# Two modulated layers: recurrent mixing, then local and context attention, with feed-forward

A Trainium2 kernel in Tile, and a series of changes to it. Each change is traced through the code, then its result is given.

The kernel is written as Python generators that `emit` interleaves by the cost each has yielded against its planned total. `setup` builds constants, `layer0_mix` runs projections, the chunked recurrence and readouts for layer 0, and `latents` runs feed-forward, attention and output for the rest. Most projections split operands into a high and a low part and take three matmuls in `mm3`, accumulating in PSUM. The modulation vectors `modT` come from `adas`, which streams weight tiles in on the sync queue, multiplies them into one PSUM tile, copies it to `md` and turns it with four small matmuls. Order comes from data dependencies and from tile slots: a tile is written only when a slot of its tag is free, and tiles of one tag are first written in code order.

## The inputs

The reference program's inputs, by name, type and shape:

~~~text
x: float32 [1, 512, 1024]
c: float32 [1, 1024]
ctx: float32 [1, 256, 1024]
c_ctx: float32 [1024]
ada_w: float32 [2, 1024, 6144]
ada_b: float32 [2, 6144]
ln_g: float32 [2, 2, 1024]
ln_b: float32 [2, 2, 1024]
ffn_w1: float32 [2, 1024, 2816]
ffn_w3: float32 [2, 1024, 2816]
ffn_w2: float32 [2, 2816, 1024]
ev_w_in: float32 [1, 1024, 2944]
ev_shift_mu: float32 [1, 2, 2688]
ev_w0: float32 [1, 2, 768]
ev_w2: float32 [1, 2, 64, 768]
ev_a0: float32 [1, 2, 768]
ev_a2: float32 [1, 2, 64, 768]
ev_g2: float32 [1, 128, 768]
ev_k_k: float32 [1, 768]
ev_k_a: float32 [1, 768]
ev_r_k: float32 [1, 12, 64]
ev_lnx_g: float32 [1, 768]
ev_lnx_b: float32 [1, 768]
ev_pool_w: float32 [1, 4, 64, 64]
ev_pool_scale: float32 [1, 256]
ev_w_out: float32 [1, 1024, 1024]
od_w_in: float32 [1, 1024, 3072]
od_rpb: float32 [1, 16, 15, 31]
od_w_out: float32 [1, 1024, 1024]
~~~

## The kernel

This version passes the check below. Parts that the changes do not touch are left out, as marked.

~~~python
from contextlib import ExitStack, contextmanager, nullcontext
from itertools import islice
from types import SimpleNamespace
import numpy as np
import concourse.bass as bass
import concourse.tile as tile
from concourse import mybir
F32 = mybir.dt.float32
F32R = mybir.dt.float32r
AF = mybir.ActivationFunctionType
ALU = mybir.AluOpType
AX = mybir.AxisListType
PSUM = bass.MemoryType.PSUM
P = 128
NX_, NT_, NS_, NAR_, NA1_, NR_, NY_ = 2, 5, 4, 1, 4, 3, 4
ND_, NK_, NBK_, NGO_, NAW_ = 6, 3, 2, 3, 4
ADA0 = 12
POOL_LO = 1
SETS = 9 * "0123"
STAGES = (
    "cl", "c0", "c1 C0", "c2 C1", "cp", "c3 C2 p9", "c4 C3 p9", "m4", "c5 C4 p9", "free", "m4", "C5 p9 ll", "s14 p18 a11 l0", "s14 p27 a18 l1 L0 l2", "s14 q27 a11 L1 l3 L2", "l4 L3 l5 L4 lp", "gend", "L5", "end",
)
CBG, CAHEAD, CEV, LBG, LAHEAD, LEV_ = 1, 8, 1, 0, 0, 9
CWR_, CWL_ = 3, 3
LATL, KEYL = 9, 0
REST = 1
POOL_S = 0
LEV = dict(c=1, C=2, p=0, s=0, q=1, m=4, a=5, l=5, L=5, X=2)
MIX = (0, 1, 2, 3, 6, 7, 4, 5)
D = 1024
KD = 8
TL, TC = 512, 256
T = TL + TC
NC = T // 64
FF = 22
NP = 6
ALPHA = 4.0 ** 0.25
LN_EPS = 1e-6
GN_EPS = 64e-5
DEC = float(np.exp(-0.5)) * 0.5
V_MU0, V_MU1, V_W0, V_A0, V_KK, V_KA, V_RK, V_LG, V_LB, V_PS, V_AB, V_C = 0, 21, 42, 54, 66, 72, 78, 84, 90, 96, 98, 194
V_NG, V_NB = 210, 242
V_N = 274
C_ID, C_BO, C_BO2, C_SEL, C_KS, C_A12, C_AI, C_MU, C_N = 0, 128, 256, 258, 260, 516, 644, 708, 712
def pieces():
    return ((0, TC, 1), (TC, TL, 0))
def strided(t, dims, offset=0):
    return bass.AP(t.tensor, t.offset + offset, [t.ap[0], *dims])
def chained(*gens):
    for g in gens:
        yield from g
class Kernel:
    def __init__(self, ctx, tc, a, out):
        self.ctx, self.tc, self.nc, self.a, self.out = ctx, tc, tc.nc, a, out
        self.now = 0
        self.ps = {}
        self.const = ctx.enter_context(tc.tile_pool(name="const", bufs=1))
        self.wp = ctx.enter_context(tc.tile_pool(name="wp", bufs=2))
    @contextmanager
    def level(self, level):
        tc, old = self.tc, self.now
        tc.cur_priority += (level - old) * 1000000
        self.now = level
        yield
        tc.cur_priority -= (level - old) * 1000000
        self.now = old
    def bank(self, tag, shape=None):
        t = self.ps[tag].tile([P, 512], F32, name=tag, tag=tag, bufs=self.banks[tag])
        if shape is None:
            return t
        n = int(np.prod(shape))
        names = "abcd"[: len(shape)]
        return t[:, :n].rearrange(
            "p (%s) -> p %s" % (" ".join(names), " ".join(names)), **dict(zip(names, shape))
        )
    def split(self, raw, shape, tag="w", bufs=2, pool=None):
        pool = pool or self.split_pool
        hi = pool.tile(shape, F32R, name=tag + "hi", tag=tag + "hi", bufs=bufs)
        lo = pool.tile(shape, F32R, name=tag + "lo", tag=tag + "lo", bufs=bufs)
        self.nc.scalar.copy(out=hi, in_=raw)
        (self.nc.gpsimd if POOL_LO else self.nc.vector).tensor_tensor(out=lo, in0=raw, in1=hi, op=ALU.subtract)
        return hi, lo
    def weight(self, src, shape):
        raw = self.wp.tile(shape, F32, name="wraw", tag="wraw", bufs=3)
        self.nc.sync.dma_start(out=raw, in_=src)
        return self.split(raw, shape, bufs=2)
    def mm3(self, ps, l, r, first, last, after=None):
        (lh, ll), (rh, rl) = l, r
        mm = self.nc.tensor.matmul
        with self.tc.issue_after(after.ins) if after else nullcontext():
            mm(ps, lhsT=lh, rhs=rh, start=first, stop=False)
        mm(ps, lhsT=lh, rhs=rl, start=False, stop=False)
        self.last = mm(ps, lhsT=ll, rhs=rh, start=False, stop=last)
    def setup(self):
        nc, a = self.nc, self.a
        vec = self.const.tile([P, V_N], F32, name="vec")
        nc.sync.dma_start(out=vec, in_=a.vec)
        cst = self.const.tile([P, C_N], F32, name="cst")
# ... lines 99 to 101 left out
        nh = self.const.tile([P, 16], F32, name="nh")
        nc.vector.memset(nh, -0.5)
        self.nhalf = nh
        self.zero = self.const.tile([P, 256], mybir.dt.bfloat16, name="zero")
        nc.vector.memset(self.zero, 0.0)
        cs = self.const.tile([P, KD, 32], F32, name="cs")
        nc.vector.memset(cs, 0.0)
        cv = vec[:, V_C:V_C + 16].rearrange("p (k i) -> p k i", i=2)
        th = self.const.tile([P, KD, 2], F32, name="th")
        nc.scalar.activation(out=th, in_=cv, func=AF.Tanh, scale=0.5)
        nc.vector.tensor_scalar(out=th, in0=th, scalar1=0.5, scalar2=0.5, op0=ALU.mult, op1=ALU.add)
        nc.vector.tensor_tensor(out=cs[:, :, 0:2], in0=cv, in1=th, op=ALU.mult)
        self.cs = cs
        self.modT = self.const.tile([P, 2, 48, 2], F32, name="modT")
        for i in range(2):
            ab = vec[:, V_AB + 48 * i:V_AB + 48 * i + 48].rearrange("p (w n) -> p w n", n=8)[:, 1::3]
            nc.vector.tensor_scalar(out=ab, in0=ab, scalar1=1.0, scalar2=None, op0=ALU.add)
        om = self.const.tile([P, 21], F32, name="om")
        nc.vector.tensor_tensor(out=om, in0=vec[:, V_MU0:V_MU0 + 21], in1=vec[:, V_MU1:V_MU1 + 21], op=ALU.add)
        nc.vector.tensor_scalar(out=om, in0=om, scalar1=-1.0, scalar2=1.0, op0=ALU.mult, op1=ALU.add)
        self.om = om
        hw = self.const.tile([P, 24], F32, name="hw")
        nc.vector.tensor_scalar(out=hw, in0=vec[:, V_W0:V_W0 + 24], scalar1=0.5, scalar2=None, op0=ALU.mult)
        self.hw0, self.ha0 = hw[:, 0:12], hw[:, 12:24]
        hk = self.const.tile([P, 12], F32, name="hk")
        nc.vector.tensor_scalar(out=hk[:, 0:6], in0=vec[:, V_KA:V_KA + 6], scalar1=0.5, scalar2=None, op0=ALU.mult)
        nc.vector.tensor_scalar(out=hk[:, 6:12], in0=hk[:, 0:6], scalar1=-1.0, scalar2=1.0, op0=ALU.mult, op1=ALU.add)
        self.hka, self.oka = hk[:, 0:6], hk[:, 6:12]
        self.norm_constants()
    def ada_loads(self, groups, new, half):
        for layer, g in groups:
            src = self.a.ada_w[layer, g]
            for part in ([slice(256 * i, 256 * i + 256) for i in range(2)] if half else [slice(0, 512)]):
                step = 2 if half else 1
                for k in range(0, KD, step):
                    w = new()
                    wv = w.rearrange("p (k c) -> p k c", k=step)
                    self.nc.sync.dma_start(out=wv, in_=src[:, k:k + step, part])
                    yield wv
    def adas(self, groups, bank, new, ahead, out, half=False):
        nc = self.nc
        loads = self.ada_loads(groups, new, half)
        ready = [next(loads) for _ in range(ahead)]
        count, step = (2, 2) if half else (4, 1)
        for layer, g in groups:
            ps = bank()
            for part in ([slice(256 * i, 256 * i + 256) for i in range(2)] if half else [slice(0, 512)]):
                for k in range(0, KD, 4):
                    while len(ready) < count:
                        ready.append(next(loads))
                    w = [ready.pop(0) for _ in range(count)]
                    first = None
                    for q in (3, 2, 1, 0):
                        with self.tc.issue_after(first.ins) if first else nullcontext():
                            mm = nc.tensor.matmul(
                                ps[32 * q:32 * q + 32, part], lhsT=self.cs[:, k + q, :], rhs=w[q // step][:, q % step, :],
                                start=k == 0, stop=k > 0, tile_position=(0, 32 * q),
                            )
                        first = first or mm
                    if k == 0 or part.stop < 512:
                        ready.extend(islice(loads, ahead - len(ready)))
                    yield 2 if half else 4
            md = out()
            nc.scalar.copy(out=md, in_=ps)
            pt = bank()[:, 0:8].rearrange("p (n i) -> p n i", i=2)
            for n in range(4):
                nc.tensor.matmul(
                    pt[:, n], lhsT=md[:, 128 * n:128 * n + 128], rhs=self.cst[:, C_SEL:C_SEL + 2], start=True, stop=True
                )
            bias = self.vec[:, V_AB + 48 * layer + 4 * g:V_AB + 48 * layer + 4 * g + 4]
            nc.vector.tensor_tensor(
                out=self.modT[:, layer, 4 * g:4 * g + 4, :], in0=pt, in1=bias.unsqueeze(2).broadcast_to([P, 4, 2]), op=ALU.add
            )
            ready.extend(islice(loads, ahead - len(ready)))
            yield 1
    def mod(self, layer, which, k, stream):
        return self.modT[:, layer, which * 8 + k, stream:stream + 1]
    def modulate(self, h, st, pools):
        nc, a = self.nc, self.a
        off, n, _ = pieces()[1 - st]
        nk, parts = KD // len(pools), []
        h[1 - st] = lambda k: tuple(x[:, k % nk, :] for x in parts[k // nk])
        for k in range(KD):
            if k % nk == 0:
                parts.append([pools[k // nk]().tile([P, nk, n], F32R, name=s) for s in ("hhi", "hlo")])
            xt = self.go("xt", n)
            nc.scalar.dma_start(out=xt, in_=a.xT[:, k, off:off + n])
            nc.vector.tensor_scalar(
                out=xt, in0=xt, scalar1=self.mod(0, 1, k, st), scalar2=self.mod(0, 0, k, st), op0=ALU.mult, op1=ALU.add
            )
            hi, lo = h[1 - st](k)
            nc.scalar.copy(out=hi, in_=xt)
            nc.vector.tensor_tensor(out=lo, in0=xt, in1=hi, op=ALU.subtract)
            yield 1
    def project(self, h, src, piece, done):
        off, n, st = piece
        with self.level(self.now - 1):
            w = [self.weight(src[:, 4 * i:4 * i + 4, :], [P, 4, P]) for i in range(2)]
        t = self.bank("g", (n,))
        for k in range(KD):
            wk = tuple(x[:, k % 4, :] for x in w[k // 4])
            self.mm3(t, wk, h[1 - st](k), k == 0, k == KD - 1)
            yield n / T
        with self.level(self.now - 1):
            done(t)
    def shift_mix(self, ft, out):
        nc, v, n = self.nc, self.vec, out.shape[1]
        def done(p):
            nc.scalar.activation(out=out, in_=p, func=AF.Copy, scale=self.om[:, ft:ft + 1])
            for mu, o, i in ((V_MU0, 1, 0), (V_MU1, 0, 1)):
                dst = out[:, o:o + n - 1]
                nc.vector.scalar_tensor_tensor(
                    out=dst, in0=p[:, i:i + n - 1], scalar=v[:, mu + ft:mu + ft + 1], in1=dst, op0=ALU.mult, op1=ALU.add
                )
        return done
    def layer0_mix(self):
        nc, a, tc = self.nc, self.a, self.tc
        dram = lambda n, name, shape: [tc.dram_tile(shape, F32, name="%s%d" % (name, i)) for i in range(n)]
        groups = lambda name, shape: [dram(3, "%s%d_" % (name, p), shape) for p in range(NP)]
        streams = lambda name, n: [[dram(1, "%s%d_%d" % (name, i, w), [P, w])[0] for w in (TL, TC)] for i in range(n)]
        self.mix_d = [dram(3, "mix%d_" % k, [P, 256]) for k in range(KD)]
        self.rkv_d, self.kk_d = streams("rkv", 18), streams("kk", NP)
        self.g_d, self.kds_d = groups("gate", [P, 256]), groups("kds", [P, 256])
        self.pt_d, self.bk_d = groups("pt", [2, P, 4, 65]), groups("bk", [2, P, 2, 4, 64])
        self.ar_d = dram(2, "ar", [2, 16, 64, 64])
        self.td_d = [dram(2, "td%d_" % i, [2, 16, 64, 64]) for i in range(2)]
        self.jobs = 0
        self.lora = [None] * 3, [None] * 3
        self.Y = {}
        pool = lambda st, name, **kw: st.enter_context(tc.tile_pool(name=name, bufs=1, **kw))
        psum = lambda st, name, tags, side="left": st.enter_context(self.psum(name, tags, side))
        C = [Job(self, p, 0) for p in range(0, NP, 2)]
        L = []
# ... lines 235 to 239 left out
        self.right = ExitStack()
        both, first = ExitStack(), ExitStack()
        psum(self.ctx, "psw", "w")
        psum(both, "psc", "cSy")
        last = ExitStack()
        psum(last, "psk", "k")
        psum(first, "psg", "g", "right")
        rp = self.rp = pool(both, "rp")
        self.turns = iter(SETS)
        self.sets = {n: pool(both, "set" + n) for n in "0123"}
        fp = self.fp = self.split_pool = pool(first, "fp", side="right")
        fk = self.fk = pool(last, "fk")
        self.S0 = rp.tile([P, NP, 2, 64], F32, name="S0")
        self.PL = rp.tile([P, NP, NC, 2], F32, name="PL")
        rm = self.rm = fk.tile([P, 4, 65], mybir.dt.bfloat16, name="rm")
        nc.vector.memset(rm, 1.0)
        nc.vector.memset(rm[:, :, 0:1], 0.0)
        with self.level(1):
            z = rp.tile([P, 512], F32, name="z", tag="x", bufs=NX_)
# ... lines 259 to 263 left out
        wslot = lambda: self.wp.tile([P, 512], F32, name="wraw", tag="wraw", bufs=3)
        def new(sets):
            slots = iter(99 * [(n, t) for t in ("lh", "lh", "tok") for n in sets])
            def tile():
                n, t = next(slots)
                return self.sets[n].tile([P, 512], F32, name="aw", tag=t, bufs=4 if t == "lh" else 2)
            return tile
        for _ in self.adas([(0, g) for g in range(4)], lambda: self.bank("g"), new("0123"), 16, wslot):
            pass
        fc = ExitStack()
        self.lp = fk, pool(fc, "fc", side="right")
        h = [None, None]
        for _ in self.modulate(h, 1, [lambda: self.lp[1]]):
            pass
        ada = self.adas([(0, g) for g in range(4, ADA0)], lambda: self.bank("g"), wslot, 2, wslot, True)
        cx, lt = pieces()
        later = chained(*(j.prep() for j in L[:1]))
        prep, chain = chained(*(j.prep() for j in C)), chained(*(chained(j.chain(), j.readouts()) for j in C))
        gemm = dict(
            cl=lambda: self.loras(h, cx), ll=lambda: self.loras(h, lt), cp=lambda: self.pools(h, cx), lp=lambda: self.pools(h, lt)
        )
        for p in range(NP):
            gemm["c%d" % p] = lambda p=p: self.gemm(h, p, cx)
            gemm["l%d" % p] = lambda p=p: self.gemm(h, p, lt)
            gemm["C%d" % p] = lambda p=p: self.keys(p, (0,))
            gemm["L%d" % p] = lambda p=p: self.keys(p, (1, 2))
        mod = self.modulate(h, 0, [lambda: fp, lambda: pool(first, "fl", side="right")])
        work = {"m": mod, "a": ada, "p": prep, "s": chain, "q": later}
        cost = dict(cl=8, ll=16, cp=5.3, lp=10.7, a=9, p=28.4, s=14)
        for line in STAGES:
            parts, rest, total = [], [], 0
            for item in line.split():
                kind, lev = item[0], LEV.get(item[0])
                if item == "gend":
                    first.close()
                    psum(self.ctx, "pss", "s", "right")
                    sp = pool(self.right, "sp", side="right")
                elif item == "end":
                    last.close()
                    psum(self.ctx, "psv", "v", "right")
                    self.yp = pool(both, "yp")
                    sp = sp, pool(self.right, "sq", side="right")
                elif item == "free":
                    fc.close()
                elif kind in work:
                    parts.append((lev, islice(work[kind], int(item[1:])), int(item[1:])))
                elif kind in "cC":
                    parts.append((lev, gemm[item](), cost.get(item, 8 if kind == "c" else 2)))
                else:
                    rest.append(self.at(lev, gemm[item]()))
                    total += cost.get(item, 16 if kind == "l" else 4)
            if rest:
                parts.append((5, chained(*rest), total * REST))
            self.emit(*parts)
        for g in (ada, prep, chain, later):
            left = len(list(g))
            assert not left, left
        with self.level(8):
            self.context(*sp)
        for i in range(NP):
            parts = [(0, L[i].chain(), 12)]
            if i + 1 < NP:
                parts.append((2, L[i + 1].prep(), 28))
            if i > 1 and i % 2 == 0:
                parts.append((2, L[i - 1].readouts(), 4))
            self.emit(*parts)
        for _ in L[NP - 1].readouts():
            pass
        both.close()
    def loras(self, h, piece):
        nc, a = self.nc, self.a
        for i in range(3):
            t = self.lora[piece[2]][i] = self.lp[piece[2]].tile([P, piece[1]], F32, name="lora", tag="lora", bufs=3)
# ... lines 337 to 342 left out
    def keys(self, p, groups):
        nc, a, V, fp = self.nc, self.a, self.nc.vector, self.fk
        tile = lambda nm, l=64: fp.tile([P, 4, l], F32, name=nm, tag="de", bufs=ND_)
        flat = lambda t: t.rearrange("p c l -> p (c l)")
        tt = lambda o, x, y, op=ALU.mult: V.tensor_tensor(out=o, in0=x, in1=y, op=op)
        lw = fp.tile([P, 3, 128], F32, name="lw", tag="lw", bufs=1)
        nc.sync.dma_start(out=lw, in_=a.lora[p])
        for g in groups:
            low = [by_group(l, g) for l in zip(*self.lora)]
            k, kk, r = (fp.tile([P, 4, 64], F32, name=n, tag="kr", bufs=NK_) for n in ("k", "kk", "r"))
# ... lines 353 to 355 left out
            for d in range(2):
# ... lines 357 to 362 left out
                q, bk = tile("q", 65), fp.tile([P, 2, 4, 64], F32, name="bk", tag="bkd", bufs=NBK_)
# ... lines 364 to 397 left out
    def go(self, name, n=T):
        return self.fp.tile([P, n], F32, name=name, tag="go", bufs=NGO_)
    def gemm(self, h, p, piece):
# ... lines 401 to 404 left out
        def project(ft, name):
            t = self.go(name, n)
            yield from self.project(h, a.w_in[ft], piece, self.shift_mix(ft, t))
            nc.sync.dma_start(out=self.rkv_d[ft][st], in_=t)
            return t
# ... lines 410 to 414 left out
        with self.level(self.now - 1):
# ... lines 416 to 418 left out
            nr = self.rp.tile([P, 2 * nt], F32, name="nr", tag="nr", bufs=2)
# ... lines 420 to 432 left out
    def pools(self, h, piece):
        for g in range(2):
            yield from self.project(h, self.a.w_in[21 + g], piece, self.pool_tile(g, piece))
    def at(self, level, gen):
        while True:
            with self.level(level):
                c = next(gen, None)
            if c is None:
                return
            yield c
    def emit(self, *parts):
        live = [[level, iter(g), n, 0.0] for level, g, n in parts if n]
        while live:
            e = min(live, key=lambda e: e[3] / e[2])
            with self.level(e[0]):
                c = next(e[1], None)
            if c is None:
                live.remove(e)
            else:
                e[3] += c
    @contextmanager
    def psum(self, name, tags, side="left"):
        with self.tc.tile_pool(name=name, bufs=1, space=PSUM, side=side) as ps:
            for t in tags:
                self.ps[t] = ps
            yield
    def pool_tile(self, g, piece):
        nc, a, vec = self.nc, self.a, self.vec
        V = nc.vector
# ... lines 462 to 464 left out
        pw = self.rp.tile([P, 64], F32, name="pw", tag="pw", bufs=1)
        nc.sync.dma_start(out=pw, in_=a.pool_w[g])
        def done(ps):
            W = n + 16
# ... lines 469 to 494 left out
    def norm_constants(self):
        nc, cp = self.nc, self.const
        self.ones = cp.tile([P, P], F32, name="ones")
        nc.vector.memset(self.ones, 1.0 / D)
        lng, lnb = (self.vec[:, v:v + 32].rearrange("p (w k) -> p w k", k=KD) for v in (V_NG, V_NB))
        self.ab = cp.tile([P, 4, 2, KD], F32, name="ab")
        for i, v in enumerate((lng, lnb)):
            nc.vector.tensor_scalar(out=self.ab[:, :, i], in0=v, scalar1=ALPHA, scalar2=None, op0=ALU.mult)
        self.lng, self.lnb = lng, lnb
        self.AB = cp.tile([P, 3, 2, KD, 2], F32, name="AB")
    def join_norm(self, i):
        V = self.nc.vector
        layer, sh = ((0, 3), (1, 0), (1, 3))[i]
        m = lambda w: self.modT[:, layer, 8 * w:8 * w + 8, :]
        wide = lambda t: t.unsqueeze(2).broadcast_to([P, KD, 2])
        A, B = self.AB[:, i, 0], self.AB[:, i, 1]
        V.tensor_tensor(out=A, in0=m(sh + 1), in1=wide(self.lng[:, i]), op=ALU.mult)
        V.tensor_tensor(out=B, in0=m(sh + 1), in1=wide(self.lnb[:, i]), op=ALU.mult)
        V.tensor_tensor(out=B, in0=B, in1=m(sh), op=ALU.add)
# ... lines 514 to 521 left out
    def context_keys(self, pool, after):
# ... lines 523 to 526 left out
        for m in range(KD):
            kc = tuple(pool.tile([P, TC], F32R, name="kc%s%d" % (s, m)) for s in ("hi", "lo"))
# ... lines 529 to 533 left out
        self.vc = pool.tile([P, 2, D], F32, name="vc")
# ... lines 535 to 547 left out
    def values(self, ap, f):
        nc = self.nc
        v = ap.tile([P, 4, D], F32, name="v")
        vs = ap.tile([P, 3, D], F32, name="vs")
# ... lines 552 to 556 left out
    def next_bank(self):
        self.turn += 1
        return self.bank("yw"[self.turn % 2])
    def queries(self, ap, f, m):
        nc, a = self.nc, self.a
        V = nc.vector
        new = lambda nm, n: [ap.tile([P, n], F32R, name=nm + s, tag=nm + s, bufs=2) for s in ("hi", "lo")]
# ... lines 564 to 573 left out
    def attention(self, ap, f, m, o):
# ... lines 575 to 579 left out
        for j in range(2):
            run = ap.tile([P, 272], F32, name="run", tag="run", bufs=2)
# ... lines 582 to 585 left out
            b = ap.tile([P, 3, 256], F32, name="bm", tag="bm", bufs=3)
# ... lines 587 to 590 left out
        for cb in range(4):
# ... lines 592 to 594 left out
            for j in range(2):
                hd = slice(64 * j, 64 * j + 64)
                ps = self.bank("y")
                lq = tuple(x[hd, cb * P:cb * P + P] for x in q)
                self.mm3(ps[:, 0:256], lq, tuple(x[hd, 64 * gs:64 * gs + 256] for x in k), True, True)
                self.mm3(ps[:, 256:512], lq, tuple(x[hd, :] for x in kc), True, True)
                loc = ps[:, 0:256].rearrange("p (g r c) -> p g r c", g=4, r=8)
                V.tensor_tensor(
                    out=loc, in0=loc, in1=bm[j][:, ty, ::-1].rearrange("p (r g c) -> p g r c", g=4, r=8), op=ALU.add
                )
                mx = ap.tile([P, 2], F32, name="mx", tag="mx", bufs=4)
                V.tensor_reduce(out=mx[:, 0:1], in_=ps, axis=AX.X, op=ALU.max, negate=True)
                s = f.tmp("s")
                nc.scalar.activation(out=s, in_=ps, func=AF.Exp, bias=mx[:, 0:1], accum_out=mx[:, 1:2])
# ... lines 609 to 611 left out
                for i in range(4):
                    nc.tensor.transpose(out=pt[:, i, :], in_=s[:, i * P:i * P + P], identity=self.ident)
                sT[j] = f.tmp("sT", "ln").rearrange("p (i t) -> p i t", i=4)
                nc.scalar.copy(out=sT[j], in_=pt)
                yield 1
            for i in range(4):
                for j in range(2):
                    if i < 2:
                        src = v[:, gs // 2 + i] if gs % 2 == 0 else vs[:, gs // 2 + i]
                    else:
                        src = vc[:, i - 2]
                    hc = slice((2 * m + j) * 64, (2 * m + j) * 64 + 64)
                    mm(po[64 * j:64 * j + 64, cb, :], lhsT=src[:, hc], rhs=sT[j][:, i, :], start=i == 0, stop=i == 3)
            if cb % 2:
                cs = slice(P * cb - P, P * cb + P)
                done = po[:, cb - 1:cb + 1].rearrange("p c t -> p (c t)")
                if m < KD - 1:
                    nc.scalar.copy(out=o[:, m, cs], in_=done)
                else:
                    hi, lo = f.act(m)
                    nc.scalar.copy(out=hi[:, cs], in_=done)
                    V.tensor_tensor(out=lo[:, cs], in0=done, in1=hi[:, cs], op=ALU.subtract)
    def mixed(self, f, o):
        for k in range(KD - 1):
            hi, lo = f.act(k)
            self.nc.scalar.copy(out=hi, in_=o[:, k, :])
            self.nc.vector.tensor_tensor(out=lo, in0=o[:, k, :], in1=hi, op=ALU.subtract)
            yield 1
    def latents(self, right):
        nc, a, tc, ctx = self.nc, self.a, self.tc, self.ctx
        self.turn = 0
        pool = lambda st, name, side="left": st.enter_context(tc.tile_pool(name=name, bufs=1, side=side))
        kv = pool(ctx, "kv")
        psl = self.psum("psl", "y")
        self.banks["y"] = 3
        ctx.enter_context(psl)
        f = Flow(self, pool(ctx, "lp"), "l", TC, TL, 0, "ywywy", LBG, dict(t=3, ln=4, f=2, whi=3, wlo=3))
        f.load()
        f.mix()
        run = lambda g: [None for _ in g]
        with self.level(LATL):
            run(f.mixer_out(0, a.w_out, MIX))
        with ExitStack() as st:
            gp = pool(st, "gp")
            new = lambda: gp.tile([P, 512], F32, name="aw", tag="aw", bufs=NAW_)
            md = lambda: gp.tile([P, 512], F32, name="md", tag="aw", bufs=NAW_)
            self.emit((LATL, f.ffn(0, gp, 4, 5), 528), (LATL, self.adas([(1, g) for g in range(12)], lambda: self.bank("v"), new, NAW_, md), 150))
            last = self.last
            self.join_norm(1)
            self.join_norm(2)
            with self.level(KEYL):
                run(self.context_keys(kv, last))
            run(f.normed(1))
        right.close()
        with ExitStack() as st:
            ap = pool(st, "ap")
            self.mask = ap.tile([P, 3, 256], F32, name="mask")
            nc.scalar.dma_start(out=self.mask, in_=a.mask)
            self.qk = [None] * KD
            o = ap.tile([P, KD, TL], F32, name="o")
            run(self.values(ap, f))
            run(self.queries(ap, f, 0))
            for m in range(KD):
                parts = [(0, self.attention(ap, f, m, o), 8)]
                if m + 1 < KD:
                    parts.append((0, self.queries(ap, f, m + 1), 16))
                else:
                    parts.append((0, self.mixed(f, o), 7))
                self.emit(*parts)
        run(f.mixer_out(2, a.w_out1))
        run(f.ffn(1, pool(ctx, "gp1"), 11, 16))
        run(f.normed(3, True))
    def run(self):
        self.setup()
        self.layer0_mix()
        self.latents(self.right)
class Flow:
    def __init__(self, kern, pool, prefix, off, n, stream, banks, bg, slots, wide=None):
        self.K, self.nc, self.pool, self.prefix = kern, kern.nc, pool, prefix
        self.ahead, self.ev = (CAHEAD, CEV) if stream else (LAHEAD, LEV_)
        self.off, self.n, self.stream, self.banks, self.bg = off, n, stream, banks, bg
        self.slots, self.turn, self.halves = slots, 0, []
        self.lo = kern.nc.gpsimd if stream else kern.nc.vector
        wide = self.wide = wide or pool
        self.xz = wide.tile([P, KD, n], F32, name=prefix + "xz")
        self.h = tuple(wide.tile([P, KD, n], F32R, name=prefix + s) for s in ("hhi", "hlo"))
    def tmp(self, name, tag="t"):
        return self.pool.tile([P, self.n], F32, name=name, tag=self.prefix + tag, bufs=self.slots[tag])
    def bank(self, n=None):
        self.turn += 1
        n = n or self.n
        if len(self.banks) > 1:
            return self.K.bank(self.banks[self.turn % len(self.banks)], (n,))
        if not self.halves:
            self.halves.append(self.K.bank(self.banks, (2, 256)))
        return self.halves[0][:, self.turn % 2, 0:n]
    def load(self):
        nc = self.nc
        for k in range(KD):
            nc.sync.dma_start(out=self.xz[:, k, :], in_=self.K.a.xp[:, k, self.off:self.off + self.n])
            nc.gpsimd.tensor_scalar(
                out=self.xz[:, k, :], in0=self.xz[:, k, :], scalar1=ALPHA, scalar2=0.0, op0=ALU.mult, op1=ALU.add
            )
    def act(self, k):
        return tuple(x[:, k, :] for x in self.h)
    def weight(self, src, shape):
        tile = lambda s, t: self.wide.tile(shape, t, name="w" + s, tag=self.prefix + "w" + s, bufs=self.slots["w" + s])
        with self.K.level(self.ahead):
            return self.fetch(tile, src, shape)
    def fetch(self, tile, src, shape):
        raw = tile("raw", F32) if self.stream else self.K.wp.tile(shape, F32, name="wraw", tag="wraw", bufs=3)
        hi, lo = tile("hi", F32R), tile("lo", F32R)
        self.nc.sync.dma_start(out=raw, in_=src)
        self.nc.scalar.copy(out=hi, in_=raw)
        self.lo.tensor_tensor(out=lo, in0=raw, in1=hi, op=ALU.subtract)
        return hi, lo
    def column(self, ps, src, nk, act, order=None, after=None):
        w, order = {}, order or range(nk)
        for k in order:
# ... lines 731 to 734 left out
            yield 1
    def gated(self, layer, which, m, ps):
        z = self.xz[:, m, :]
        self.nc.vector.scalar_tensor_tensor(
            out=z, in0=ps, scalar=self.K.mod(layer, which, m, self.stream), in1=z, op0=ALU.mult, op1=ALU.add
        )
    def sums(self, m):
        K, nc = self.K, self.nc
        V, G = nc.vector, nc.gpsimd
# ... lines 744 to 762 left out
    def normed(self, i, last=False):
        K, nc, n = self.K, self.nc, self.n
        V, G = nc.vector, nc.gpsimd
# ... lines 766 to 769 left out
        mu, sv = self.tmp("mu", "ln"), self.pool.tile([P, 2, nt], F32, name="sv", tag=self.prefix + "sv", bufs=1)
# ... lines 771 to 838 left out
    def ffn(self, layer, gp, per, bufs):
        K, nc, n, a = self.K, self.nc, self.n, self.K.a
        for f0 in range(0, FF, per):
            fs = range(f0, min(f0 + per, FF))
            g = {}
            for f in fs:
                pl = [self.bank() for _ in range(2)]
                for ps, src in zip(pl, (a.w1, a.w3)):
                    yield from self.column(ps, src[layer, f], KD, self.act)
                g[f] = gp.tile([P, 2, n], F32R, name="g", tag=self.prefix + "g", bufs=bufs)
                with K.level(self.ev):
                    sl = self.tmp("sl", "f")
                    nc.scalar.activation(out=sl, in_=pl[0], func=AF.Silu)
                    nc.vector.tensor_tensor(out=sl, in0=sl, in1=pl[1], op=ALU.mult)
                    nc.scalar.copy(out=g[f][:, 0], in_=sl)
                    nc.vector.tensor_tensor(out=g[f][:, 1], in0=sl, in1=g[f][:, 0], op=ALU.subtract)
            for m in range(KD):
                ps = self.bank()
                yield from self.column(ps, a.w2[layer, m][:, fs[0]:fs[-1] + 1, :], len(fs), lambda k: (g[f0 + k][:, 0], g[f0 + k][:, 1]))
                with K.level(self.ev):
                    self.gated(layer, 5, m, ps)
                if fs[-1] == FF - 1:
                    with K.level(self.bg):
                        self.sums(m)
class Job:
    def __init__(self, kern, pair, sg, after=None):
        self.K, self.nc, self.pair, self.sg, self.after = kern, kern.nc, pair, sg, after
        self.hd = [slice(0, 64), slice(64, 128)]
        self.v = "v" if sg else "w"
    def m(self, l, nm, shape, n=1):
        return self.sets[l].tile([P, *shape], F32, name=nm, tag=nm, bufs=n)
    def x(self, nm, shape):
        return self.K.rp.tile([P, *shape], F32, name=nm, tag="x", bufs=NX_)
    def t(self, nm, shape):
        return self.K.rp.tile([P, *shape], F32, name=nm, tag="t", bufs=NT_)
    def s(self, nm, shape=(4, 64)):
        return self.K.rp.tile([P, *shape], F32, name=nm, tag="s", bufs=NS_)
    def prep(self):
        self.sets = []
        yield from self.head()
        yield from self.inverse()
    def head(self):
        K, nc, hd = self.K, self.nc, self.hd
        V = nc.vector
        self.turn = K.jobs % 2
        K.jobs += 1
        self.AR = K.rp.tile([P, 16, 64], F32, name="AR", tag="AR", bufs=NAR_)
# ... lines 886 to 889 left out
        ST = self.ST = [K.rp.tile([P, 2, 4, 2, 64], F32, name="ST", tag="ST", bufs=4) for h in range(2)]
# ... lines 891 to 895 left out
        for l, p in enumerate((self.pair, self.pair + 1)):
            self.sets.append(K.sets[next(K.turns)])
            self.value_group(l, p)
            yield 1
            for d in range(2):
                g = grp(d, sg)
                dv = slice(None, None, -1) if d else slice(None)
                o65 = slice(64, 0, -1) if d else slice(1, 65)
                kk, r = self.s("kk"), self.s("r")
                for t, src in ((kk, K.kk_d[p]), (r, K.rkv_d[p])):
                    nc.sync.dma_start(out=t.rearrange("p c l -> p (c l)"), in_=by_group(src, g))
                Pt, bk = self.s("Pt", (4, 65)), self.x("bk", (2, 4, 64))
                nc.sync.dma_start(out=Pt, in_=K.pt_d[p][g][d])
                nc.sync.dma_start(out=bk, in_=K.bk_d[p][g][d])
                lh = self.LH[l][d] = [self.m(l, "lh", (4, 128), 4) for h in range(2)]
                V.tensor_tensor(out=lh[0][:, :, 0:64], in0=kk[:, :, dv], in1=Pt[:, :, 0:64], op=ALU.mult)
                V.tensor_tensor(out=lh[0][:, :, 64:128], in0=r, in1=Pt[:, :, o65], op=ALU.mult)
                nc.scalar.copy(out=lh[1][hd[1]], in_=lh[0][hd[1]])
                self.scores(l, d, bk)
                self.tokens(l, d, bk)
                yield 1.2
            us = slice(8 * l, 8 * l + 8)
            for h in range(2):
                nc.sync.dma_start(out=K.ar_d[self.turn][h, us].rearrange("u p t -> p u t"), in_=self.AR[hd[h], us])
    def value_group(self, l, p):
        K, nc, hd, sg = self.K, self.nc, self.hd, self.sg
        v, vr = self.s("v", (256,)), self.s("vr", (256,))
        nc.sync.dma_start(out=v, in_=by_group(K.rkv_d[12 + p], sg))
        vs = v
        if sg:
            vs = self.s("vs", (256,))
            nc.sync.dma_start(out=vs, in_=by_group(K.rkv_d[12 + p], grp(1, sg)))
        nc.gpsimd.tensor_scalar(out=vr, in0=vs[:, ::-1], scalar1=1.0, scalar2=0.0, op0=ALU.mult, op1=ALU.add)
        pt = K.bank("w", (2, 2, 2, 64))
        for n in range(2):
            for d, t in enumerate((v, vr)):
                nc.tensor.transpose(
                    out=pt[:, n, d].rearrange("p h i -> p (h i)"), in_=t[:, 128 * n:128 * n + 128], identity=K.ident
                )
        for q in range(2):
            for h in range(2):
                self.evac(self.ST[h][hd[1 - h], l, q::2], pt[hd[q], :, :, h, :], q == h)
    def evac(self, out, in_, act):
        if act:
            self.nc.scalar.copy(out=out, in_=in_)
        else:
            self.nc.vector.tensor_copy(out, in_)
    def scores(self, l, d, bk):
        K, nc, hd, cst = self.K, self.nc, self.hd, self.K.cst
        V, LH = nc.vector, self.LH[l][d]
        tt = lambda o, x, y, op=ALU.mult: V.tensor_tensor(out=o, in0=x, in1=y, op=op)
        m_ks = cst[:, C_KS + 128 * d:C_KS + 128 * d + 128].unsqueeze(1)
        if d == 0:
            self.RB[l], self.A1[l] = self.m(l, "RB", (8, 64)), K.rp.tile([P, 8, 64], F32, name="A1", tag="A1", bufs=NA1_)
        us, du = slice(8 * l + 4 * d, 8 * l + 4 * d + 4), slice(4 * d, 4 * d + 4)
        ps = [K.bank("w", (4, 128)) for _ in range(2)]
        for w in range(2):
            for c in range(4):
                for h in range(2):
                    nc.tensor.matmul(
                        ps[w][hd[h ^ w], c, :], lhsT=bk[hd[h], w, c, :], rhs=LH[0][hd[h], c, :],
                        start=True, stop=True,
                    )
        pb = ps[0]
        tt(self.A1[l][:, du], pb[:, :, 0:64], cst[:, C_A12:C_A12 + 64].unsqueeze(1).broadcast_to([P, 4, 64]))
        nc.scalar.copy(out=self.AR[:, us], in_=pb[:, :, 0:64])
        tt(self.RB[l][:, du], pb[:, :, 64:128], m_ks[:, :, 64:128].broadcast_to([P, 4, 64]))
        for h in range(2):
            o = hd[1 - h]
            tt(LH[h][o], ps[1][o], m_ks[o].broadcast_to([64, 4, 128]))
    def tokens(self, l, d, bk):
        K, nc, hd = self.K, self.nc, self.hd
        pt = K.bank("w", (2, 4, 64))
        for n in range(2):
            for w in range(2):
                nc.tensor.transpose(
                    out=pt[:, n, 2 * w:2 * w + 2].rearrange("p h i -> p (h i)"),
                    in_=bk[:, w, 2 * n:2 * n + 2].rearrange("p c l -> p (c l)"), identity=K.ident,
                )
        tk = self.TOK[l][d] = self.m(l, "tok", (2, 4, 64), 2)
        for q in range(2):
            for h in range(2):
                i = pt[hd[q], :, 1:3] if h else pt[hd[q], :, 0::3]
                o = tk[hd[h], ::-1] if h else tk[hd[h]]
                self.evac(o.rearrange("p s c i -> p c s i")[:, q::2], i, True)
    def inverse(self):
        K, nc, hd, cst = self.K, self.nc, self.hd, self.K.cst
        V = nc.vector
# ... lines 984 to 999 left out
        Z = K.rp.tile([P, 8, 8], F32, name="Z", tag="Z", bufs=1)
# ... lines 1001 to 1011 left out
        TT = self.TT = [self.m(l, "TT", (8, 64)) for l in range(2)]
# ... lines 1013 to 1024 left out
        def s1(g):
            px = K.bank(self.v, (8, 64))
            for u, h in uh:
                mm(px[hd[h], u, :], lhsT=A1[g][hd[h], u, :], rhs=Tm[g][hd[h], u, :], start=True, stop=True)
            X1[g] = self.t("X1", (8, 64))
            nc.scalar.copy(out=X1[g], in_=px)
# ... lines 1031 to 1037 left out
        def s3(g):
            p2 = K.bank(self.v, (8, 64))
            for u, h in uh:
                mm(p2[hd[h], u, :], lhsT=X1[g][hd[h], u, :], rhs=TT[g][hd[h], u, :], start=True, stop=True)
            V.tensor_tensor(out=TT[g], in0=TT[g], in1=p2, op=ALU.subtract)
# ... lines 1043 to 1060 left out
    def chain(self):
        K, nc, hd, p, sg = self.K, self.nc, self.hd, self.pair, self.sg
        V = nc.vector
        LH, TOK, RB, TT, ST = self.LH, self.TOK, self.RB, self.TT, self.ST
# ... lines 1065 to 1068 left out
        for si in range(4):
# ... lines 1070 to 1073 left out
            g = K.rp.tile([P, 2, 2, 64], F32, name="g", tag="g", bufs=2)
# ... lines 1075 to 1114 left out
            for d in range(2):
                key = p, grp(d, sg)
                if key not in K.Y:
                    own = sg and p == 2
                    K.Y[key] = (K.yp if own else K.rp).tile([P, 2, 4, 64], F32, name="Y", tag="Y", bufs=2)
# ... lines 1120 to 1125 left out
    def readouts(self):
        K, nc, hd, rp = self.K, self.nc, self.hd, self.K.rp
        V = nc.vector
        tt = lambda o, x, y, op=ALU.mult: V.tensor_tensor(out=o, in0=x, in1=y, op=op)
        tile = lambda nm: rp.tile([P, 4, 64], F32, name=nm, tag="ro", bufs=NR_)
        for l, g in [(l, g) for g in ((1, 2) if self.sg else (0,)) for l in range(2)]:
            p = self.pair + l
            col = lambda base: K.vec[:, base + p:base + p + 1]
            flat = lambda t: t.rearrange("p c l -> p (c l)")
            kds, v, gt = tile("kds"), tile("v"), tile("gt")
            for t, src in ((kds, K.kds_d[p][g]), (v, by_group(K.rkv_d[12 + p], g)), (gt, K.g_d[p][g])):
                nc.sync.dma_start(out=flat(t), in_=src)
            y = K.Y[self.pair, g][:, l]
            st = rp.tile([P, 4, 6], F32, name="st", tag="st", bufs=2)
            mv = rp.tile([P, 4, 2], F32, name="mv", tag="mv", bufs=2)
            for c in range(4):
                V.bn_stats(out=st[:, c, :], in_=y[:, c, :])
            for c in range(4):
                V.bn_aggr(out=mv[:, c, :], in_=st[:, c, :])
            V.tensor_scalar(out=mv[:, :, 1], in0=mv[:, :, 1], scalar1=GN_EPS, scalar2=None, op0=ALU.add)
            nc.gpsimd.tensor_tensor(out=mv[:, :, 1], in0=mv[:, :, 1], in1=K.nhalf[:, 0:4], op=ALU.pow)
            for c in range(4):
                V.tensor_scalar(
                    out=y[:, c, :], in0=y[:, c, :], scalar1=mv[:, c, 0:1], scalar2=mv[:, c, 1:2], op0=ALU.subtract, op1=ALU.mult
                )
            pt = K.bank("w", (2, 4, 64))
            nc.tensor.matmul(flat(pt[:, 0]), lhsT=K.cst[:, C_BO:C_BO + 128], rhs=flat(kds), start=True, stop=True)
            for n in range(2):
                nc.tensor.transpose(
                    out=flat(pt[:, 1, 2 * n:2 * n + 2]), in_=flat(y[:, 2 * n:2 * n + 2]), identity=K.ident
                )
            tt(v, v, pt[:, 0])
            z = tile("z")
            for q in range(2):
                for h in range(2):
                    nc.scalar.activation(
                        out=z[hd[h], q::2], in_=pt[hd[q], 1, h::2], func=AF.Identity,
                        scale=col(V_LG)[hd[h]], bias=col(V_LB)[hd[h]],
                    )
            nc.gpsimd.tensor_tensor(out=z, in0=z, in1=v, op=ALU.add)
            tt(z, z, gt)
            nc.gpsimd.dma_start(out=K.mix_d[p][g], in_=flat(z))
            yield 1
def grp(d, q):
    return (q, (0, 2, 1)[q])[d]
def rev(s):
    return 3 - s if s < 4 else 15 - s
def by_group(streams, g):
    return streams[0][:, 256 * g - 256:256 * g] if g else streams[1]
# ... lines 1175 to 1210 left out
def layout(x, c, ctx, c_ctx, ada_w, ada_b, ln_g, ln_b, ffn_w1, ffn_w3, ffn_w2, ev_w_in, ev_shift_mu, ev_w0, ev_w2,
           ev_a0, ev_a2, ev_g2, ev_k_k, ev_k_a, ev_r_k, ev_lnx_g, ev_lnx_b, ev_pool_w, ev_pool_scale, ev_w_out,
           od_w_in, od_rpb, od_w_out):
    A = np.asarray
# ... lines 1215 to 1242 left out
def kernel(**inputs):
# ... lines 1244 to 1247 left out
    args = {
        n: nc.dram_tensor(n, v.shape, mybir.dt.from_np(v.dtype), kind="ExternalInput").ap() for n, v in arrays.items()
    }
    out = nc.dram_tensor("out", (P, KD, TL), F32, kind="ExternalOutput").ap()
# ... lines 1252 to 1258 left out
~~~

## The check

Each version is built for the chip and then run in the instruction-level simulator with its race detector on. The run must end, and the outputs must be finite and agree with the reference within bounds. A version can fail by a data race (a PSUM bank conflict among them), a semaphore race, a deadlock, NaN or inf, wrong values, a read of memory that it has not written, or a refusal by the build. The simulator fills memory that was never written with NaN and refuses most reads of bytes that still belong to an earlier tile. Tile gives a tile its slot at its first write; tiles of one tag take their slots in the order in which the code first writes them, while other ready work may be reordered; a deadlock over slots is found when the kernel is built.

## Change 1, to the kernel above

~~~diff
--- before.py
+++ after.py
@@ -655,7 +655,7 @@
             gp = pool(st, "gp")
             new = lambda: gp.tile([P, 512], F32, name="aw", tag="aw", bufs=NAW_)
             md = lambda: gp.tile([P, 512], F32, name="md", tag="aw", bufs=NAW_)
-            self.emit((LATL, f.ffn(0, gp, 4, 5), 528), (LATL, self.adas([(1, g) for g in range(12)], lambda: self.bank("v"), new, NAW_, md), 150))
+            self.emit((LATL, f.ffn(0, gp, 4, 5), 528), (LATL, self.adas([(1, g) for g in range(12)], lambda: self.bank("v"), new, NAW_ - 1, md), 150))
             last = self.last
             self.join_norm(1)
             self.join_norm(2)
~~~

The change lowers the look-ahead that `latents` passes to `adas` for layer 1 from `NAW_` to `NAW_ - 1`, leaving the `aw` tag at `NAW_` buffers. Two things are to be checked: whether the `while len(ready) < count` loop always finds enough tiles in `loads` for four matmuls, and whether the weight tiles and `md` can share the `aw` slots without a circular wait.

For layer 1 `half` is false, so `ada_loads` yields 8 tiles for each of 12 groups, 96 in all, and every group runs two batches with `count` 4. With `ahead` 3, `ready` reaches each batch with three tiles and the `while` loop draws one more. Three follow after `k == 0` and three after the `modT` write. Each batch therefore uses exactly four, the last `next(loads)` fetches tile 96, and the final `islice` ends quietly. `pop(0)` keeps the order of k.

The four matmuls of a batch start with q = 3, which reads the fourth tile, and the others are issued after it. All four tiles must be resident together, and `aw` has four slots. The next tiles are written after these matmuls in the code. `md` comes after the second batch, when `ready` is empty, and its readers stand before the three tiles of the next refill.

At every first write at most three earlier `aw` tiles still have readers to come. Each slot wait points back to earlier instructions, so no circle forms.

Verdict: it passes the check.

Result: the version passed the check.

## Change 2, to the kernel above

~~~diff
--- before.py
+++ after.py
@@ -158,8 +158,11 @@
                                 start=k == 0, stop=k > 0, tile_position=(0, 32 * q),
                             )
                         first = first or mm
-                    if k == 0 or part.stop < 512:
-                        ready.extend(islice(loads, ahead - len(ready)))
+                    while len(ready) < ahead:
+                        l = next(loads, None)
+                        if l is None:
+                            break
+                        ready.append(l)
                     yield 2 if half else 4
             md = out()
             nc.scalar.copy(out=md, in_=ps)
~~~

The change makes `adas` refill `ready` up to `ahead` after every batch of matmuls, including a group's last batch before `md = out()`. Two things are to be checked: whether `md` can get an `aw` slot in `latents` without waiting on matmuls of the next group, and whether the `wraw` slots suffice for the prefetched tiles, `md` and the tiles of `weight`.

`latents` passes `ahead` 4, and `aw` has four slots for weight tiles and `md` together. In the first group tiles 0 to 3 feed the first batch and tiles 4 to 7 the second. After the second batch the new loop draws four more, tiles 8 to 11 of the next group, before `md = out()`. Tiles of one tag are first written in code order, so these four take every slot that tiles 4 to 7 give up, and `md` is fifth.

Tiles 8 to 11 are released only by the next group's first four matmuls. Those write that group's `ps`, a `v` tile. `pt` is a `v` tile too and stands before that `ps`, so it must be written first, by matmuls that read `md`. `md` waits for a slot, the slot for the matmuls, the matmuls for `pt`, and `pt` for `md`, however many `v` banks exist.

On `wraw` the second layer 0 call prefetches two tiles, which leaves a third slot for `md`, or for a raw tile that `split` reads at once. That place holds; the circle on `aw` stops the build.

Verdict: it deadlocks.

Result: the version deadlocked.

~~~text
DeadlockException: Deadlock detected!
Tile md_14877 (needed by I-14878, InstTensorCopy from kernel.py::168) is waiting for a slot of tag 'aw' of pool 'gp' (bufs=4); all of that tag's slots are held by aw_14795, aw_14797, aw_14799, aw_14801.
Tile whi_17949 (needed by I-17952, InstTensorCopy from kernel.py::728) is waiting for a slot of tag 'cwhi' of pool 'sp' (bufs=3); all of that tag's slots are held by whi_17891, whi_17909, whi_17931.
Tile wraw_18010 (needed by I-18013, InstDMACopy from kernel.py::727) is waiting for a slot of tag 'cwraw' of pool 'sp' (bufs=3); all of that tag's slots are held by wraw_17948, wraw_17970, wraw_17988.
Tile whi_18568 (needed by I-18571, InstTensorCopy from kernel.py::728) is waiting for a slot of tag 'lwhi' of pool 'lp' (bufs=3); all of that tag's slots are held by whi_18514, whi_18532, whi_18550.
[cut]
~~~

## Change 3, to the kernel above

~~~diff
--- before.py
+++ after.py
@@ -18,7 +18,7 @@
 POOL_LO = 1
 SETS = 9 * "0123"
 STAGES = (
-    "cl", "c0", "c1 C0", "c2 C1", "cp", "c3 C2 p9", "c4 C3 p9", "m4", "c5 C4 p9", "free", "m4", "C5 p9 ll", "s14 p18 a11 l0", "s14 p27 a18 l1 L0 l2", "s14 q27 a11 L1 l3 L2", "l4 L3 l5 L4 lp", "gend", "L5", "end",
+    "cl", "c0", "c1 C0", "c2 C1", "cp", "c3 C2 p9", "c4 C3 p9", "m4", "c5 C4 p9", "free", "m4", "C5 p9 ll", "s14 p18 a20 l0", "s14 p27 a32 l1 L0 l2", "s14 q27 a20 L1 l3 L2", "l4 L3 l5 L4 lp", "gend", "L5", "end",
 )
 CBG, CAHEAD, CEV, LBG, LAHEAD, LEV_ = 1, 8, 1, 0, 0, 9
 CWR_, CWL_ = 3, 3
~~~

The change raises the three `a` counts in `STAGES` from 11, 18 and 11 to 20, 32 and 20, leaving `adas` as it is. Two things are to be checked: whether `emit` and the `assert not left` accept counts that differ from the number of yields of `ada`, and whether the new interleaving keeps the `wraw` slots and `g` banks free of a circular wait.

Each of the eight groups of `ada` yields four times for its batches and once at the end, 40 yields in all. The first stage's `islice` takes 20, the second asks for 32 and gets the other 20, and the third gets none. `emit` reads an exhausted part as `None` and removes it, and the counts serve otherwise only as nonzero divisors. `list(ada)` is empty, so the `assert` holds, and the work ends before `gend` closes the `g` pool.

`emit` ranks each part by its own `e[3] / e[2]`, so the other parts keep their order among themselves. With them `ada` shares slots of `wraw` and `g`. Over a yield it holds at most two of three `wraw` slots. A raw tile of `weight` takes the third, and `split` reads it before the next raw tile. `md` is written when `ready` is empty.

On `g`, `ada` holds only `ps` over a yield, since `pt` is opened and read within one step after `ps` is copied. The printed project adds one `t`. Counts 11, 18 and 11 already put that pair side by side, so two banks are there, and at each first write at most one earlier tile of these is unread. Every wait still points back in the code.

Verdict: it passes the check.

Result: the version passed the check.

## Change 4, to the kernel above

~~~diff
--- before.py
+++ after.py
@@ -172,7 +172,6 @@
             nc.vector.tensor_tensor(
                 out=self.modT[:, layer, 4 * g:4 * g + 4, :], in0=pt, in1=bias.unsqueeze(2).broadcast_to([P, 4, 2]), op=ALU.add
             )
-            ready.extend(islice(loads, ahead - len(ready)))
             yield 1
     def mod(self, layer, which, k, stream):
         return self.modT[:, layer, which * 8 + k, stream:stream + 1]
~~~

The change removes the refill of `ready` that `adas` performs after each group's `modT` write. Two things are to be checked: whether the `while len(ready) < count` loop supplies every batch of a following group from `loads` without running out, and whether loads issued at that later point can get `aw` and `wraw` slots without a circular wait.

A group of the layer 1 call needs two batches of four and `ada_loads` yields eight tiles for it. Without the last refill `ready` is empty when the next group starts, so the `while` loop draws four. The refill after `k == 0` draws the other four. The half form needs four batches of two: the loop draws the first two and the refills the other six. The first layer 0 call, with `ahead` 16, still finds twelve tiles at its second group. Demand equals supply, 8 a group, so `next(loads)` never meets the end.

On `aw`, `md` is written when `ready` is empty, and the `C_SEL` matmuls that read it stand before the next group's loads. These four tiles find four slots without an unread holder ahead of them in the code. On `wraw`, two tiles at most are held over a yield, and a raw tile takes the third slot until `split` has read it.

At each first write the earlier unread tiles leave a slot, so every wait points to earlier code. The loads come later, but nothing they wait for depends on them.

Verdict: it passes the check.

Result: the version passed the check.

## Change 5, on top of change 1

~~~diff
--- before.py
+++ after.py
@@ -13,17 +13,18 @@
 PSUM = bass.MemoryType.PSUM
 P = 128
 NX_, NT_, NS_, NAR_, NA1_, NR_, NY_ = 2, 5, 4, 1, 4, 3, 4
-ND_, NK_, NBK_, NGO_, NAW_ = 6, 3, 2, 3, 4
+ND_, NK_, NBK_, NGO_, NAW_ = 6, 3, 2, 3, 3
 ADA0 = 12
 POOL_LO = 1
 SETS = 9 * "0123"
 STAGES = (
-    "cl", "c0", "c1 C0", "c2 C1", "cp", "c3 C2 p9", "c4 C3 p9", "m4", "c5 C4 p9", "free", "m4", "C5 p9 ll", "s14 p18 a11 l0", "s14 p27 a18 l1 L0 l2", "s14 q27 a11 L1 l3 L2", "l4 L3 l5 L4 lp", "gend", "L5", "end",
+    "cl", "c0", "c1 C0", "c2 C1", "cp", "c3 C2 p9", "c4 C3 p9", "m4", "c5 C4 p9", "free", "m4", "C5 p9 ll", "s14 p18 a20 l0", "s14 p27 a32 l1 L0 l2", "s14 q27 a20 L1 l3 L2", "l4 L3 l5 L4 lp", "gend", "L5", "end",
 )
 CBG, CAHEAD, CEV, LBG, LAHEAD, LEV_ = 1, 8, 1, 0, 0, 9
 CWR_, CWL_ = 3, 3
 LATL, KEYL = 9, 0
 REST = 1
+ALEAD = 6
 POOL_S = 0
 LEV = dict(c=1, C=2, p=0, s=0, q=1, m=4, a=5, l=5, L=5, X=2)
 MIX = (0, 1, 2, 3, 6, 7, 4, 5)
@@ -128,39 +129,28 @@
         nc.vector.tensor_scalar(out=hk[:, 6:12], in0=hk[:, 0:6], scalar1=-1.0, scalar2=1.0, op0=ALU.mult, op1=ALU.add)
         self.hka, self.oka = hk[:, 0:6], hk[:, 6:12]
         self.norm_constants()
-    def ada_loads(self, groups, new, half):
+    def ada_loads(self, groups, new):
         for layer, g in groups:
-            src = self.a.ada_w[layer, g]
-            for part in ([slice(256 * i, 256 * i + 256) for i in range(2)] if half else [slice(0, 512)]):
-                step = 2 if half else 1
-                for k in range(0, KD, step):
-                    w = new()
-                    wv = w.rearrange("p (k c) -> p k c", k=step)
-                    self.nc.sync.dma_start(out=wv, in_=src[:, k:k + step, part])
-                    yield wv
-    def adas(self, groups, bank, new, ahead, out, half=False):
+            for k in range(KD):
+                w = new()
+                self.nc.sync.dma_start(out=w, in_=self.a.ada_w[layer, g, :, k, :])
+                yield w
+    def adas(self, groups, bank, new, ahead, out):
         nc = self.nc
-        loads = self.ada_loads(groups, new, half)
+        loads = self.ada_loads(groups, new)
         ready = [next(loads) for _ in range(ahead)]
-        count, step = (2, 2) if half else (4, 1)
         for layer, g in groups:
             ps = bank()
-            for part in ([slice(256 * i, 256 * i + 256) for i in range(2)] if half else [slice(0, 512)]):
-                for k in range(0, KD, 4):
-                    while len(ready) < count:
-                        ready.append(next(loads))
-                    w = [ready.pop(0) for _ in range(count)]
-                    first = None
-                    for q in (3, 2, 1, 0):
-                        with self.tc.issue_after(first.ins) if first else nullcontext():
-                            mm = nc.tensor.matmul(
-                                ps[32 * q:32 * q + 32, part], lhsT=self.cs[:, k + q, :], rhs=w[q // step][:, q % step, :],
-                                start=k == 0, stop=k > 0, tile_position=(0, 32 * q),
-                            )
-                        first = first or mm
-                    if k == 0 or part.stop < 512:
-                        ready.extend(islice(loads, ahead - len(ready)))
-                    yield 2 if half else 4
+            for k in range(KD):
+                q = k % 4
+                w = next(loads, None)
+                if w is not None:
+                    ready.append(w)
+                nc.tensor.matmul(
+                    ps[32 * q:32 * q + 32, :], lhsT=self.cs[:, k, :], rhs=ready.pop(0), start=k < 4, stop=k >= 4,
+                    tile_position=(0, 32 * q),
+                )
+                yield 1
             md = out()
             nc.scalar.copy(out=md, in_=ps)
             pt = bank()[:, 0:8].rearrange("p (n i) -> p n i", i=2)
@@ -172,7 +162,6 @@
             nc.vector.tensor_tensor(
                 out=self.modT[:, layer, 4 * g:4 * g + 4, :], in0=pt, in1=bias.unsqueeze(2).broadcast_to([P, 4, 2]), op=ALU.add
             )
-            ready.extend(islice(loads, ahead - len(ready)))
             yield 1
     def mod(self, layer, which, k, stream):
         return self.modT[:, layer, which * 8 + k, stream:stream + 1]
@@ -275,7 +264,7 @@
         h = [None, None]
         for _ in self.modulate(h, 1, [lambda: self.lp[1]]):
             pass
-        ada = self.adas([(0, g) for g in range(4, ADA0)], lambda: self.bank("g"), wslot, 2, wslot, True)
+        ada = self.adas([(0, g) for g in range(4, ADA0)], lambda: self.bank("g"), wslot, 2, wslot)
         cx, lt = pieces()
         later = chained(*(j.prep() for j in L[:1]))
         prep, chain = chained(*(j.prep() for j in C)), chained(*(chained(j.chain(), j.readouts()) for j in C))
~~~

The change rewrites `adas` to load and multiply one tile per step, sets `NAW_` to 3, adjusts the `a` counts in `STAGES`, and adds an unused `ALEAD`. Two things are to be checked: whether prefetched tiles and `md` fit the three `aw` and `wraw` slots without a circular wait, and whether `start=k < 4` makes each quadrant of `ps` accumulate exactly its two products.

`latents` passes `NAW_ - 1`, now 2, and `aw` has three slots. Each step writes tile k + 2, if one is left, before the matmul that pops tile k, so at most two earlier tiles are unread and the third slot is free. After k = 7, `ready` holds at most two tiles of the next group. `md` takes the third slot, and the `C_SEL` matmuls read it before the next load is written.

The layer 0 call on `wraw` also passes 2. Two tiles are held over a yield, and a raw tile of `weight` takes the third slot until `split` has read it; `md` fits likewise. The first layer 0 call, with `ahead` 16, has at most seventeen tiles unread, and any seventeen in a row put at most four on a set's `lh` and two on its `tok`, which are the slots there. Every slot wait points to earlier code. Eight groups of nine yields make 72, the sum of 20, 32 and 20, so the `assert` holds.

Quadrant q receives k = q with `start` and k = q + 4 without. The Trainium skill's PSUM page says that a starting matmul clears the written-bits of its bank only in the quadrants it writes. Each output covers 32 partitions, one quadrant, so the second product adds to the first and to nothing else.

Verdict: it passes the check.

Result: the version passed the check.
